# A change to a kernel

A Trainium2 kernel in Tile. Each change is traced through the code before it is run; then its result is given, and at the end why.

## The inputs

From the reference program:

~~~python
D_MODEL = 2048
BATCH = 1
SEQ = 256
DEPTH = 2
N_A_LAYERS = DEPTH // 2
N_B_LAYERS = DEPTH - N_A_LAYERS
EPS = 1e-6
GLA_HEADS = 4
GLA_DK = D_MODEL // 2 // GLA_HEADS
GLA_DV = D_MODEL // GLA_HEADS
GLA_GATE_RANK = 16
GLA_GATE_TAU = 16.0
GLA_CHUNK = 64
GLA_QK_W = GLA_HEADS * GLA_DK
GLA_V_W = GLA_HEADS * GLA_DV
GLA_IN_W = 2 * GLA_QK_W + 2 * GLA_V_W + GLA_GATE_RANK
SB_HEADS = 16
SB_HEAD_DIM = D_MODEL // SB_HEADS
SB_W = SB_HEADS * SB_HEAD_DIM
SB_BLOCK = 128
D_FF = -(-8 * D_MODEL // (3 * 256)) * 256
kernel_name = "yoco_gla_stick_breaking_hybrid"
_drawn_inputs = setup_inputs
def setup_inputs(seed: int = 0) -> dict:
    key = jax.random.key(seed)
    ks = jax.random.split(key, 20)
    f32 = jnp.float32
    def nrm(k, shape, fan_in):
        return jax.random.normal(k, shape, f32) * (fan_in ** -0.5)
    def gain(k, shape):
        return 1.0 + 0.01 * jax.random.normal(k, shape, f32)
    return {
        "x": jax.random.normal(ks[0], (BATCH, SEQ, D_MODEL), f32),
        "attn_norm_w": gain(ks[1], (DEPTH, D_MODEL)),
        "ffn_norm_w": gain(ks[2], (DEPTH, D_MODEL)),
        "gla_w_in": nrm(ks[3], (N_A_LAYERS, D_MODEL, GLA_IN_W), D_MODEL),
        "gla_w_gate_up": nrm(ks[4], (N_A_LAYERS, GLA_GATE_RANK, GLA_QK_W), GLA_GATE_RANK),
        "gla_b_gate": 0.1 * jax.random.normal(ks[5], (N_A_LAYERS, GLA_QK_W), f32),
        "gla_gnorm_w": gain(ks[6], (N_A_LAYERS, GLA_DV)),
        "gla_w_out": nrm(ks[7], (N_A_LAYERS, GLA_V_W, D_MODEL), GLA_V_W),
        "kv_norm_w": gain(ks[8], (D_MODEL,)),
        "sb_w_kv": nrm(ks[9], (D_MODEL, 2 * SB_W), D_MODEL),
        "sb_w_q": nrm(ks[10], (N_B_LAYERS, D_MODEL, SB_W), D_MODEL),
        "sb_w_out": nrm(ks[11], (N_B_LAYERS, SB_W, D_MODEL), SB_W),
        "ffn_w_gate_up": nrm(ks[12], (DEPTH, D_MODEL, 2 * D_FF), D_MODEL),
        "ffn_w_down": nrm(ks[13], (DEPTH, D_FF, D_MODEL), D_FF),
        "final_norm_w": gain(ks[14], (D_MODEL,)),
    }
def setup_inputs(seed=0):
    import zlib
    import numpy as np
    out = dict(_drawn_inputs(seed))
    spreads = {}
    factors = {'attn_norm_w': 4.212,
     'ffn_norm_w': 18.287,
     'gla_gnorm_w': 22.982,
     'kv_norm_w': 187.646,
     'final_norm_w': 173.097}
    for name, (base, spread) in spreads.items():
        noise = np.random.default_rng([zlib.crc32(name.encode()), seed]).standard_normal(out[name].shape)
        drawn = base * np.exp(spread * noise) if base else spread * noise
        out[name] = __import__('jax').numpy.asarray(drawn.astype(out[name].dtype))
    for name, factor in factors.items():
        out[name] = (out[name] * factor).astype(out[name].dtype)
    return out
~~~

## The kernel

This version passes the check below.

~~~python
from contextlib import ExitStack
import concourse.bass as bass
import concourse.tile as tile
from concourse import mybir
from concourse._compat import with_exitstack
from concourse.masks import make_identity
F32 = mybir.dt.float32
F32R = mybir.dt.float32r
I32 = mybir.dt.int32
U8 = mybir.dt.uint8
AF = mybir.ActivationFunctionType
ALU = mybir.AluOpType
PSUM = bass.MemoryType.PSUM
P = 128
D = 2048
S = 256
NT = S // P
KD = D // P
NB = 512
NCB = D // NB
EPS = 1e-6
GH = 4
GDK = 256
GDV = 512
GKT = GH * GDK // P
TAU = 16.0
RANK = 16
QKW = GH * GDK
VW = GH * GDV
GIN = 2 * QKW + 2 * VW + RANK
SH = 16
HD = 128
DFF = 5632
LEVELS = (128, 64, 32, 16, 8, 4, 2, 1)
NEG = -1.0e30
PASSES = ((0, 1, 2, 3), (4, 5, 6, 7), (8, 9, 10))
@with_exitstack
def trunk_kernel(
    ctx: ExitStack,
    tc: tile.TileContext,
    x: bass.AP,
    attn_norm_w: bass.AP,
    ffn_norm_w: bass.AP,
    gla_w_in: bass.AP,
    gla_w_gate_up: bass.AP,
    gla_b_gate: bass.AP,
    gla_gnorm_w: bass.AP,
    gla_w_out: bass.AP,
    kv_norm_w: bass.AP,
    sb_w_kv: bass.AP,
    sb_w_q: bass.AP,
    sb_w_out: bass.AP,
    ffn_w_gate_up: bass.AP,
    ffn_w_down: bass.AP,
    final_norm_w: bass.AP,
    out: bass.AP,
):
    nc = tc.nc
    v, a, pe, g = nc.vector, nc.scalar, nc.tensor, nc.gpsimd
    const = ctx.enter_context(tc.tile_pool(name="const", bufs=1))
    xt = ctx.enter_context(tc.tile_pool(name="xt", bufs=2))
    wraw = ctx.enter_context(tc.tile_pool(name="wraw", bufs=4))
    wsp = ctx.enter_context(tc.tile_pool(name="wsp", bufs=3))
    stat = ctx.enter_context(tc.tile_pool(name="stat", bufs=2))
    ps_acc = ctx.enter_context(tc.tile_pool(name="ps_acc", bufs=4, space=PSUM))
    ps_tr = ctx.enter_context(tc.tile_pool(name="ps_tr", bufs=2, space=PSUM))
    ps_x = ctx.enter_context(tc.tile_pool(name="ps_x", bufs=2, space=PSUM))
    h = const.tile([P, NT, D], F32, name="h")
    def load_x(nb):
        for t in range(NT):
            nc.sync.dma_start(h[:, t, nb * NB : (nb + 1) * NB], x[t * P : (t + 1) * P, nb * NB : (nb + 1) * NB])
    ident = const.tile([P, P], F32, name="ident")
    make_identity(nc, ident)
    ones = const.tile([P, P], F32, name="ones")
    g.memset(ones, 1.0)
    neg_half = const.tile([P, NT], F32, name="neg_half")
    g.memset(neg_half, -0.5)
    rows = (("attn0", attn_norm_w[0], 16), ("ffn0", ffn_norm_w[0], 16), ("kv", kv_norm_w, 16), ("attn1", attn_norm_w[1], 16),
            ("ffn1", ffn_norm_w[1], 16), ("gnorm", gla_gnorm_w, 4), ("bgate", gla_b_gate, 8))
    gains = const.tile([P, sum(n for _, _, n in rows)], F32, name="gains")
    col = {}
    def load_gains(rows, at, name, eng=nc.sync):
        n_rows = sum(n for _, _, n in rows)
        gains_in = const.tile([n_rows, P], F32, name=name)
        o = 0
        for key, src, n in rows:
            eng.dma_start(gains_in[o : o + n, :], src.rearrange("(n p) -> n p", p=P))
            col[key] = at + o
            o += n
        gps = ps_tr.tile([P, 512], F32, name="tr")
        pe.transpose(gps[:, :n_rows], gains_in, ident[:n_rows, :n_rows])
        v.tensor_copy(gains[:, at : at + n_rows], gps[:, :n_rows])
    def gain(key, k):
        return gains[:, col[key] + k : col[key] + k + 1]
    def load_w(ap, k0, nk, c0, ncol, dst=None):
        raw = wraw.tile([P, 1024], F32, name="raw")
        hi, lo = dst or (wsp.tile([P, 1024], F32R, name="hi"), wsp.tile([P, 1024], F32R, name="lo"))
        n = nk * ncol
        nc.sync.dma_start(
            raw[:, :n].rearrange("p (k c) -> p k c", k=nk),
            ap[k0 * P : (k0 + nk) * P, c0 : c0 + ncol].rearrange("(k p) c -> p k c", p=P),
        )
        a.copy(hi[:, :n], raw[:, :n])
        v.tensor_tensor(lo[:, :n], raw[:, :n], hi.bitcast(F32)[:, :n], ALU.subtract)
        return (hi[:, :n].rearrange("p (k c) -> p k c", k=nk), lo[:, :n].rearrange("p (k c) -> p k c", k=nk))
    def gemm_tok(w_ap, kt, lhs, c0, evac, k_row0=0, before=None):
        acc = [ps_acc.tile([P, NB], F32, name="acc") for _ in range(NT)]
        k0 = 0
        while k0 < kt:
            nk = 1 if before is not None and k0 < 2 else 2
            hi, lo = load_w(w_ap, k_row0 + k0, nk, c0, NB)
            if before is not None:
                before(k0)
            for j in range(nk):
                k = k0 + j
                for t in range(NT):
                    xh, xl = lhs(k, t)
                    for n, (l, r) in enumerate(((xh, hi), (xh, lo), (xl, hi))):
                        pe.matmul(acc[t], l, r[:, j, :], start=(k == 0 and n == 0), stop=(k == kt - 1 and n == 2))
            k0 += nk
        for t in range(NT):
            evac(t, acc[t])
    def gemm_tok_in_turn(w_ap, kt, lhs, c0, evac, k_row0):
        wh, wl = (w.rearrange("p (n a) c -> p n (a c)", n=4) for w in xt_pair())
        parts = []
        for i, k0 in enumerate(range(0, kt, 2)):
            parts.append(load_w(w_ap, k_row0 + k0, 2, c0, NB, (wh[:, i, :], wl[:, i, :]) if i < 4 else None))
        for t in range(NT):
            acc = ps_acc.tile([P, NB], F32, name="acc")
            for k in range(kt):
                xh, xl = lhs(k, t)
                hi, lo = (w[:, k % 2, :] for w in parts[k // 2])
                for n, (l, r) in enumerate(((xh, hi), (xh, lo), (xl, hi))):
                    pe.matmul(acc, l, r, start=(k == 0 and n == 0), stop=(k == kt - 1 and n == 2))
            evac(t, acc)
    def gemm_col(w_ap, c0, nct, rhs, evac):
        nk = 1024 // (nct * P)
        acc = [ps_acc.tile([P, NB], F32, name="acc") for _ in range(nct)]
        for k0 in range(0, KD, nk):
            hi, lo = load_w(w_ap, k0, nk, c0, nct * P)
            for j in range(nk):
                xh, xl = rhs(k0 + j)
                for c in range(nct):
                    cs = slice(c * P, (c + 1) * P)
                    first, last = k0 + j == 0, k0 + j == KD - 1
                    pe.matmul(acc[c][:, :S], hi[:, j, cs], xh, start=first, stop=False)
                    pe.matmul(acc[c][:, :S], hi[:, j, cs], xl, start=False, stop=False)
                    pe.matmul(acc[c][:, :S], lo[:, j, cs], xh, start=False, stop=last)
        for c in range(nct):
            evac(c, acc[c][:, :S])
    def xt_pair():
        return xt.tile([P, KD, S], F32R, name="xth"), xt.tile([P, KD, S], F32R, name="xtl")
    def split_scaled(dst_h, dst_l, src, scale):
        a.mul(dst_h, src, scale)
        v.scalar_tensor_tensor(dst_l, src, scale, dst_h.bitcast(F32), ALU.mult, ALU.subtract)
    def make_xt(src, nb, dsts):
        for j0 in (0, 2):
            tp = ps_tr.tile([P, 512], F32, name="tr")
            for j in (j0, j0 + 1):
                for t in range(NT):
                    o = (j - j0) * S + t * P
                    pe.transpose(tp[:, o : o + P], src(t)[:, j * P : (j + 1) * P], ident)
            for j in (j0, j0 + 1):
                k = nb * 4 + j
                for key, kk, xh, xl in dsts:
                    split_scaled(xh[:, k, :], xl[:, k, :], tp[:, (j - j0) * S : (j - j0 + 1) * S], gain(key, kk + (j if key == "gnorm" else k)))
    def sumsq(ss, src):
        junk = stat.tile([P, NB], F32, name="junk")
        a.activation(junk, src, AF.Square, accum_out=ss)
    def inv_rms(ss, n, name):
        nt = ss.shape[1]
        s = stat.tile([P, nt], F32, name=f"{name}_s")
        v.tensor_reduce(s, ss, axis=mybir.AxisListType.X, op=ALU.add)
        v.tensor_scalar(s, s, 1.0 / n, EPS, ALU.mult, ALU.add)
        r = stat.tile([P, nt], F32, name=f"{name}_r")
        g.tensor_tensor(r, s, neg_half[:, :nt], ALU.pow)
        return r
    def along_tokens(r, name):
        dg = stat.tile([P, NT, P], F32, name="diag", bufs=1)
        bp = ps_tr.tile([P, 512], F32, name="tr")
        for t in range(NT):
            v.tensor_scalar(dg[:, t, :], ident, r[:, t : t + 1], None, ALU.mult)
            pe.matmul(bp[:, t * P : (t + 1) * P], ones, dg[:, t, :], start=True, stop=True)
        b = stat.tile([P, S], F32, name=name, bufs=1)
        v.tensor_copy(b, bp[:, :S])
        return b
    def norm_block(ss, nb, dsts):
        for t in range(NT):
            sumsq(ss[:, t, nb : nb + 1], h[:, t, nb * NB : (nb + 1) * NB])
        make_xt(lambda t: h[:, t, nb * NB : (nb + 1) * NB], nb, dsts)
    def residual_gemm(w_ap, kt, lhs, k_row0, after=None, after_tile=None):
        for nb in range(NCB):
            def evac(t, acc, nb=nb):
                hs = h[:, t, nb * NB : (nb + 1) * NB]
                v.tensor_tensor(hs, acc, hs, ALU.add)
                if after_tile is not None:
                    after_tile(nb, t)
            if after_tile is not None and nb == NCB - 1:
                gemm_tok_in_turn(w_ap, kt, lhs, nb * NB, evac, k_row0)
            else:
                gemm_tok(w_ap, kt, lhs, nb * NB, evac, k_row0)
            if after is not None:
                after(nb)
    def ffn(layer, xh, xl, r, **after):
        w_gu, w_dn = ffn_w_gate_up[layer], ffn_w_down[layer]
        lhs = lambda k, t: (xh[:, k, t * P : (t + 1) * P], xl[:, k, t * P : (t + 1) * P])
        with tc.tile_pool(name=f"ffn{layer}", bufs=2) as fp:
            for blocks in PASSES:
                hid = []
                for b in blocks:
                    hh = fp.tile([P, 4, S], F32R, name="hid_h", bufs=4)
                    hl = fp.tile([P, 4, S], F32R, name="hid_l", bufs=4)
                    hid.append((hh, hl))
                    sg = [fp.tile([P, NB], F32, name="sg", bufs=4) for _ in range(NT)]
                    def evac_gate(t, acc, sg=sg):
                        a.activation(sg[t], acc, AF.Silu, scale=r[:, t : t + 1])
                    def evac_up(t, acc, sg=sg, hh=hh, hl=hl):
                        v.scalar_tensor_tensor(sg[t], acc, r[:, t : t + 1], sg[t], ALU.mult, ALU.mult)
                        tp = ps_tr.tile([P, 512], F32, name="tr")
                        for j in range(4):
                            pe.transpose(tp[:, j * P : (j + 1) * P], sg[t][:, j * P : (j + 1) * P], ident)
                        tv = tp.rearrange("p (j c) -> p j c", j=4)
                        ts = slice(t * P, (t + 1) * P)
                        a.copy(hh[:, :, ts], tv)
                        v.tensor_tensor(hl[:, :, ts], tv, hh.bitcast(F32)[:, :, ts], ALU.subtract)
                    gemm_tok(w_gu, KD, lhs, b * NB, evac_gate)
                    gemm_tok(w_gu, KD, lhs, DFF + b * NB, evac_up)
                def hid_lhs(k, t, hid=hid):
                    hh, hl = hid[k // 4]
                    ts = slice(t * P, (t + 1) * P)
                    return hh[:, k % 4, ts], hl[:, k % 4, ts]
                residual_gemm(w_dn, 4 * len(blocks), hid_lhs, blocks[0] * 4, **(after if blocks is PASSES[-1] else {}))
    w_in = gla_w_in[0]
    ah, al = xt_pair()
    a_rhs = lambda k: (ah[:, k, :], al[:, k, :])
    a_lhs = lambda k, t: (ah[:, k, t * P : (t + 1) * P], al[:, k, t * P : (t + 1) * P])
    oh, ol = xt_pair()
    load_gains(rows[:1], 0, "gains_a", a)
    load_x(0)
    with tc.tile_pool(name="gla", bufs=1) as gp:
        rg = gp.tile([P, NT, VW], F32, name="rg")
        ss = stat.tile([P, NT, NCB], F32, name="ss")
        r0 = None
        def first(k0):
            nonlocal r0
            nb = k0 // 4
            if k0 % 4 == 0:
                make_xt(lambda t: h[:, t, nb * NB : (nb + 1) * NB], nb, [("attn0", 0, ah, al)])
                if nb + 1 < NCB:
                    load_x(nb + 1)
                else:
                    load_gains(rows[1:], rows[0][2], "gains_b")
            if k0 in (8, 14):
                for b in ((0, 1) if k0 == 8 else (2, 3)):
                    for t in range(NT):
                        sumsq(ss[:, t, b : b + 1], h[:, t, b * NB : (b + 1) * NB])
            if k0 == 14:
                r0 = inv_rms(ss, D, "n")
        def r_block(nb, before=None):
            def evac_r(t, acc):
                a.mul(rg[:, t, nb * NB : (nb + 1) * NB], acc, r0[:, t : t + 1])
            gemm_tok(w_in, KD, a_lhs, 2 * QKW + VW + nb * NB, evac_r, before=before)
        r_block(0, first)
        r0_bc = along_tokens(r0, "r_bc")
        rq_bc = stat.tile([P, S], F32, name="rq_bc", bufs=1)
        v.tensor_scalar(rq_bc, r0_bc, GDK**-0.5, None, ALU.mult)
        HP = P // 2
        mk = gp.tile([P, len(LEVELS) - 1, HP], U8, name="mk")
        mf = gp.tile([P, HP], F32, name="mf")
        for n, m in enumerate(LEVELS[1:]):
            g.memset(mf, 1.0)
            blk = mf.rearrange("p (b c) -> p b c", c=m)
            g.affine_select(blk, blk, [[-2 * m, HP // m], [0, m]], ALU.is_ge, 0.0, base=0, channel_multiplier=1)
            g.affine_select(blk, blk, [[2 * m, HP // m], [0, m]], ALU.is_ge, 0.0, base=m - 1, channel_multiplier=-1)
            v.tensor_copy(mk[:, n, :], mf)
        mk_d = gp.tile([P, P], U8, name="mk_d")
        v.tensor_copy(mk_d, ident)
        tc.keep_in_program_order(a.preload_act_table_set("natural_log_exp_and_others"))
        gl = gp.tile([P, S], F32, name="gl")
        def evac_gl(c, acc):
            v.tensor_tensor(gl, acc, r0_bc, ALU.mult)
        gemm_col(w_in, GIN - P, 1, a_rhs, evac_gl)
        wgu = gp.tile([P, QKW], F32, name="wgu", tag="vt", bufs=2)
        g.memset(wgu, 0.0)
        nc.sync.dma_start(wgu[P - RANK : P, :], gla_w_gate_up[0])
        B = gp.tile([P, GKT, S], F32, name="B")
        ab = gp.tile([P, GKT, S], F32, name="lev", bufs=2)
        for k0 in range(0, GKT, 2):
            up = ps_x.tile([P, 512], F32, name="px")
            for j in (0, 1):
                k = k0 + j
                us = up[:, j * S : (j + 1) * S]
                pe.matmul(us, wgu[:, k * P : (k + 1) * P], gl, start=True, stop=True)
            for j in (0, 1):
                k = k0 + j
                us = up[:, j * S : (j + 1) * S]
                a.activation(ab[:, k, :], us, AF.Abs, bias=gain("bgate", k))
                v.tensor_scalar(B[:, k, :], us, gain("bgate", k), 0.0, ALU.add, ALU.min)
        a.activation(ab, ab, AF.Exp, scale=-1.0)
        a.activation(ab, ab, AF.Ln, bias=1.0)
        for k in range(GKT):
            v.tensor_tensor_scan(B[:, k, :], B[:, k, :], ab[:, k, :], 0.0, ALU.add, ALU.subtract)
        qt = gp.tile([P, GKT, S], F32, name="qt")
        kt = gp.tile([P, GKT, S], F32, name="kt")
        for dst, c0, sc in ((qt, 0, rq_bc), (kt, QKW, r0_bc)):
            for pr in range(GKT // 2):
                def evac_qk(c, acc, dst=dst, pr=pr, sc=sc):
                    v.tensor_tensor(dst[:, 2 * pr + c, :], acc, sc, ALU.mult)
                gemm_col(w_in, c0 + pr * 2 * P, 2, a_rhs, evac_qk)
        sc_in = gp.tile([P, GH, NT, P], F32, name="sc_in")
        sc_x = gp.tile([P, GH, P], F32, name="sc_x")
        v.memset(sc_in, 0.0)
        def level(n, m):
            if m:
                lev = gp.tile([P, GKT, S], F32, name="lev", bufs=2)
                two = lambda z, m=m: z.rearrange("p k (b c) -> p (k b) c", c=2 * m)
                Bv, lv, qv, kv = two(B), two(lev), two(qt), two(kt)
                nblk = GKT * S // (2 * m)
                v.tensor_tensor(lv, Bv, Bv[:, :, m - 1 : m].broadcast_to([P, nblk, 2 * m]), ALU.subtract)
                a.activation(lv[:, :, m:], lv[:, :, m:], AF.Exp, scale=1.0 / TAU)
                a.activation(lv[:, :, :m], lv[:, :, :m], AF.Exp, scale=-1.0 / TAU)
                v.tensor_tensor(lv[:, :, m:], lv[:, :, m:], qv[:, :, m:], ALU.mult)
                v.tensor_tensor(lv[:, :, :m], lv[:, :, :m], kv[:, :, :m], ALU.mult)
                lk, lq = lev, lev
            else:
                lk, lq = kt, qt
            if m == P:
                sp = ps_x.tile([P, 512], F32, name="px")
                for hd in range(GH):
                    for j in (0, 1):
                        pe.matmul(sp[:, hd * P : (hd + 1) * P], lk[:, 2 * hd + j, 0:P], lq[:, 2 * hd + j, P:S], start=j == 0, stop=j == 1)
                v.tensor_copy(sc_x, sp.rearrange("p (h c) -> p h c", h=GH))
                return
            if m:
                sp = ps_x.tile([P, 512], F32, name="px")
                for x8 in range(GH * NT):
                    hd, ts = x8 // NT, slice(x8 % NT * P, (x8 % NT + 1) * P)
                    for j in (0, 1):
                        later = lq[:, 2 * hd + j, ts].rearrange("p (b c) -> p b c", c=2 * m)[:, :, m:]
                        pe.matmul(sp[:, x8 * HP : (x8 + 1) * HP], lk[:, 2 * hd + j, ts], later, start=j == 0, stop=j == 1)
                v.copy_predicated(
                    sc_in.rearrange("p h t (b c) -> p (h t) b c", c=2 * m)[:, :, :, m:],
                    mk[:, n - 1 : n, :].rearrange("p x (b c) -> p x b c", c=m).broadcast_to([P, GH * NT, HP // m, m]),
                    sp.rearrange("p (x b c) -> p x b c", x=GH * NT, c=m),
                )
                return
            for h0 in (0, 2):
                sp = ps_x.tile([P, 512], F32, name="px")
                for x4 in range(4):
                    hd, ts = h0 + x4 // NT, slice(x4 % NT * P, (x4 % NT + 1) * P)
                    for j in (0, 1):
                        pe.matmul(sp[:, x4 * P : (x4 + 1) * P], lk[:, 2 * hd + j, ts], lq[:, 2 * hd + j, ts], start=j == 0, stop=j == 1)
                v.copy_predicated(
                    sc_in[:, h0 : h0 + 2].rearrange("p h t c -> p (h t) c"),
                    mk_d.rearrange("p (x c) -> p x c", x=1).broadcast_to([P, 4, P]),
                    sp.rearrange("p (x c) -> p x c", x=4),
                )
        levels = list(enumerate(LEVELS + (0,)))
        for nb in range(1, GH):
            for n, m in levels[(nb - 1) * 2 : nb * 2]:
                level(n, m)
            r_block(nb)
        for n, m in levels[(GH - 1) * 2 :]:
            level(n, m)
        a.activation(rg, rg, AF.Silu)
        for hd in range(GH):
            vt = gp.tile([P, NT, GDV], F32, name="vt", tag="vt", bufs=2)
            def evac_v(t, acc, vt=vt):
                a.mul(vt[:, t, :], acc, r0[:, t : t + 1])
            gemm_tok(w_in, KD, a_lhs, 2 * QKW + hd * NB, evac_v)
            og = [gp.tile([P, GDV], F32, name="og", bufs=2) for _ in range(NT)]
            sso = stat.tile([P, NT, 1], F32, name="sso")
            ops = []
            for t in range(NT):
                op = ps_x.tile([P, 512], F32, name="px")
                if t == 1:
                    pe.matmul(op, sc_x[:, hd, :], vt[:, 0, :], start=True, stop=False)
                pe.matmul(op, sc_in[:, hd, t, :], vt[:, t, :], start=t == 0, stop=True)
                sumsq(sso[:, t, :], op)
                ops.append(op)
            ro = inv_rms(sso, GDV, "o")
            for t in range(NT):
                v.scalar_tensor_tensor(og[t], ops[t], ro[:, t : t + 1], rg[:, t, hd * NB : (hd + 1) * NB], ALU.mult, ALU.mult)
            make_xt(lambda t, og=og: og[t], hd, [("gnorm", 0, oh, ol)])
    lhs_of = lambda xh, xl: (lambda k, t: (xh[:, k, t * P : (t + 1) * P], xl[:, k, t * P : (t + 1) * P]))
    fh, fl = xt_pair()
    ss = stat.tile([P, NT, NCB], F32, name="ss")
    residual_gemm(gla_w_out[0], KD, lhs_of(oh, ol), 0, lambda nb, ss=ss: norm_block(ss, nb, [("ffn0", 0, fh, fl)]))
    r1 = inv_rms(ss, D, "n")
    kh, kl = xt_pair()
    qh, ql = xt_pair()
    ss = stat.tile([P, NT, NCB], F32, name="ss")
    ffn(0, fh, fl, r1, after=lambda nb, ss=ss: norm_block(ss, nb, [("kv", 0, kh, kl), ("attn1", 0, qh, ql)]))
    r2 = inv_rms(ss, D, "n")
    r2_bc = along_tokens(r2, "r_bc")
    rq_bc = stat.tile([P, S], F32, name="rq_bc", bufs=1)
    v.tensor_scalar(rq_bc, r2_bc, HD**-0.5, None, ALU.mult)
    k_lhs = lhs_of(kh, kl)
    oh, ol = xt_pair()
    with tc.tile_pool(name="sb", bufs=1) as sp_:
        tc.keep_in_program_order(a.preload_act_table_set("natural_log_exp_and_others"))
        upto = sp_.tile([P, P], F32, name="upto")
        g.memset(upto, 1.0)
        g.affine_select(upto, upto, [[-1, P]], ALU.is_ge, 0.0, base=0, channel_multiplier=1)
        tri_r = sp_.tile([P, P], F32R, name="tri_r")
        v.tensor_copy(tri_r, upto)
        ones_r = sp_.tile([P, P], F32R, name="ones_r")
        v.tensor_copy(ones_r, ones)
        ZA, ZW = 2 * S, 3 * S
        pen = sp_.tile([P, ZW], F32, name="pen")
        g.memset(pen, 0.0)
        for o in (0, S, ZA, ZA + P):
            g.affine_select(pen[:, o : o + P], pen[:, o : o + P], [[1, P]], ALU.is_gt, NEG, base=0, channel_multiplier=-1)
        vv = sp_.tile([P, NT, D], F32, name="vv")
        for nb in range(NCB):
            def evac_v(t, acc, nb=nb):
                a.mul(vv[:, t, nb * NB : (nb + 1) * NB], acc, r2[:, t : t + 1])
            gemm_tok(sb_w_kv, KD, k_lhs, D + nb * NB, evac_v)
        kk = sp_.tile([P, SH, S], F32, name="kk")
        for pr in range(SH // 2):
            def evac_k(c, acc, pr=pr):
                v.tensor_tensor(kk[:, 2 * pr + c, :], acc, r2_bc, ALU.mult)
            gemm_col(sb_w_kv, pr * 2 * P, 2, lambda k: (kh[:, k, :], kl[:, k, :]), evac_k)
        def attend(pr, qp):
            za = ps_x.tile([P, 512], F32, name="px")
            zb = ps_x.tile([P, 512], F32, name="px")
            for c in (0, 1):
                pe.matmul(za[:, c * S : (c + 1) * S], kk[:, 2 * pr + c, 0:P], qp[:, c, :], start=True, stop=True)
                pe.matmul(zb[:, c * P : (c + 1) * P], kk[:, 2 * pr + c, P:S], qp[:, c, P:S], start=True, stop=True)
            z = sp_.tile([P, ZW], F32, name="z", bufs=2)
            v.tensor_tensor(z[:, :ZA], za, pen[:, :ZA], ALU.add)
            v.tensor_tensor(z[:, ZA:], zb[:, :S], pen[:, ZA:], ALU.add)
            e = sp_.tile([P, ZW], F32, name="e", bufs=2)
            a.activation(e, z, AF.Abs)
            a.activation(e, e, AF.Exp, scale=-1.0)
            a.activation(e, e, AF.Ln, bias=1.0)
            v.scalar_tensor_tensor(e, z, 0.0, e, ALU.max, ALU.add)
            fh_ = sp_.tile([P, ZW], F32R, name="fh", bufs=2)
            fl_ = sp_.tile([P, ZW], F32R, name="fl", bufs=2)
            a.copy(fh_, e)
            v.tensor_tensor(fl_, e, fh_.bitcast(F32), ALU.subtract)
            ca = ps_x.tile([P, 512], F32, name="px")
            cb = ps_x.tile([P, 512], F32, name="px")
            pe.matmul(ca, tri_r, fh_[:, :ZA], start=True, stop=False)
            pe.matmul(ca, tri_r, fl_[:, :ZA], start=False, stop=False)
            pe.matmul(cb[:, :S], tri_r, fh_[:, ZA:], start=True, stop=False)
            pe.matmul(cb[:, :S], tri_r, fl_[:, ZA:], start=False, stop=True)
            late = ca.rearrange("p (c t) -> p c t", c=2)[:, :, P:S]
            pe.matmul(late, ones_r, fh_[:, ZA:].rearrange("p (c t) -> p c t", c=2), start=False, stop=False)
            pe.matmul(late, ones_r, fl_[:, ZA:].rearrange("p (c t) -> p c t", c=2), start=False, stop=True)
            v.tensor_tensor(z[:, :ZA], z[:, :ZA], ca, ALU.subtract)
            v.tensor_tensor(z[:, ZA:], z[:, ZA:], cb[:, :S], ALU.subtract)
            a.activation(z, z, AF.Exp)
            op = ps_tr.tile([P, 512], F32, name="tr")
            for c in (0, 1):
                hs = slice((2 * pr + c) * HD, (2 * pr + c + 1) * HD)
                pe.matmul(op[:, c * S : (c + 1) * S], vv[:, 0, hs], z[:, c * S : (c + 1) * S], start=True, stop=False)
                pe.matmul(op[:, c * S + P : (c + 1) * S], vv[:, 1, hs], z[:, ZA + c * P : ZA + (c + 1) * P], start=False, stop=True)
            o2 = op.rearrange("p (c t) -> p c t", c=2)
            a.copy(oh[:, 2 * pr : 2 * pr + 2, :], o2)
            v.tensor_tensor(ol[:, 2 * pr : 2 * pr + 2, :], o2, oh.bitcast(F32)[:, 2 * pr : 2 * pr + 2, :], ALU.subtract)
        for pr in range(SH // 2):
            qp = sp_.tile([P, 2, S], F32, name="qp", bufs=2)
            def evac_q(c, acc, qp=qp):
                v.tensor_tensor(qp[:, c, :], acc, rq_bc, ALU.mult)
            gemm_col(sb_w_q[0], pr * 2 * P, 2, lambda k: (qh[:, k, :], ql[:, k, :]), evac_q)
            attend(pr, qp)
    fh, fl = xt_pair()
    ss = stat.tile([P, NT, NCB], F32, name="ss")
    residual_gemm(sb_w_out[0], KD, lhs_of(oh, ol), 0, lambda nb, ss=ss: norm_block(ss, nb, [("ffn1", 0, fh, fl)]))
    r3 = inv_rms(ss, D, "n")
    ss = stat.tile([P, NT, NCB], F32, name="ss")
    late = ctx.enter_context(tc.tile_pool(name="late", bufs=1))
    fw = late.tile([P, D], F32, name="fw")
    a.dma_start(fw, final_norm_w.rearrange("(o d) -> o d", o=1).broadcast_to([P, D]))
    def last(nb, t):
        hs = lambda b: h[:, t, b * NB : (b + 1) * NB]
        fs = lambda b: fw[:, b * NB : (b + 1) * NB]
        sumsq(ss[:, t, nb : nb + 1], hs(nb))
        if nb + 1 < NCB:
            v.tensor_tensor(hs(nb), hs(nb), fs(nb), ALU.mult)
            return
        r = inv_rms(ss[:, t : t + 1, :], D, "y")
        for b in range(NCB):
            if b == NCB - 1:
                v.scalar_tensor_tensor(hs(b), hs(b), r, fs(b), ALU.mult, ALU.mult)
            elif b % 2:
                a.mul(hs(b), hs(b), r)
            else:
                v.tensor_scalar(hs(b), hs(b), r, None, ALU.mult)
            nc.sync.dma_start(out[t * P : (t + 1) * P, b * NB : (b + 1) * NB], hs(b))
    ffn(1, fh, fl, r3, after_tile=last)
_INS = ['x', 'attn_norm_w', 'ffn_norm_w', 'gla_w_in', 'gla_w_gate_up', 'gla_b_gate', 'gla_gnorm_w', 'gla_w_out',
        'kv_norm_w', 'sb_w_kv', 'sb_w_q', 'sb_w_out', 'ffn_w_gate_up', 'ffn_w_down', 'final_norm_w']
def build(tc, aps):
    d = dict(zip(_INS, aps))
    d['x'] = d['x'].rearrange("b s d -> (b s) d")
    d['gla_b_gate'] = d['gla_b_gate'].rearrange("l d -> (l d)")
    d['gla_gnorm_w'] = d['gla_gnorm_w'].rearrange("l d -> (l d)")
    trunk_kernel(tc, *[d[n] for n in _INS], aps[-1].rearrange("b s d -> (b s) d"))
def kernel(**inputs):
    import numpy as _np
    import concourse.bacc as _bacc
    import concourse.tile as _tile
    from concourse import mybir as _mybir
    from concourse.bass_utils import run_bass_kernel_spmd as _run
    nc = _bacc.Bacc("TRN2", target_bir_lowering=False, num_devices=1)
    arrays, args = {}, []
    for name in _INS:
        arr = _np.ascontiguousarray(inputs[name])
        arrays[f"in_{name}_dram"] = arr
        args.append(nc.dram_tensor(f"in_{name}_dram", arr.shape, _mybir.dt.from_np(arr.dtype), kind="ExternalInput").ap())
    args.append(nc.dram_tensor("out_0_dram", (1, S, D), _mybir.dt.from_np(_np.dtype("float32")), kind="ExternalOutput").ap())
    with _tile.TileContext(nc, schedule_with_timeline_sim=True) as tc:
        build(tc, args)
    r = _run(nc, [arrays], core_ids=[0])
    return r.results[0]["out_0_dram"]
~~~

## The check

Each version is built for the chip and then run in the instruction-level simulator with its race detector on. The run must end, and the outputs must be finite and agree with the reference within bounds. A version can fail by a data race, a semaphore race, a deadlock, NaN or inf, wrong values, a read of memory that it has not written, or a refusal by the build. The simulator fills memory that was never written with NaN and refuses most reads of bytes that still belong to an earlier tile. Tile gives a tile its slot at its first write; tiles of one tag take their slots in the order in which the code first writes them, while other ready work may be reordered; a deadlock over slots is found when the kernel is built.

## Change 1, to the kernel above

~~~diff
--- before.py
+++ after.py
@@ -121,7 +121,7 @@
         for t in range(NT):
             evac(t, acc[t])
     def gemm_tok_in_turn(w_ap, kt, lhs, c0, evac, k_row0):
-        wh, wl = (w.rearrange("p (n a) c -> p n (a c)", n=4) for w in xt_pair())
+        wh, wl = (w.rearrange("p (n a) s c -> p n (a s c)", n=8)[:, i : i + 4] for w in xt_pair()[2:] for i in (0, 4))
         parts = []
         for i, k0 in enumerate(range(0, kt, 2)):
             parts.append(load_w(w_ap, k_row0 + k0, 2, c0, NB, (wh[:, i, :], wl[:, i, :]) if i < 4 else None))
@@ -133,23 +133,28 @@
                 for n, (l, r) in enumerate(((xh, hi), (xh, lo), (xl, hi))):
                     pe.matmul(acc, l, r, start=(k == 0 and n == 0), stop=(k == kt - 1 and n == 2))
             evac(t, acc)
-    def gemm_col(w_ap, c0, nct, rhs, evac):
+    def gemm_col(w_ap, c0, nct, xhl, dst, scale):
         nk = 1024 // (nct * P)
         acc = [ps_acc.tile([P, NB], F32, name="acc") for _ in range(nct)]
         for k0 in range(0, KD, nk):
             hi, lo = load_w(w_ap, k0, nk, c0, nct * P)
             for j in range(nk):
-                xh, xl = rhs(k0 + j)
+                both = xhl[:, k0 + j].rearrange("p s c -> p (s c)")
+                first, last = k0 + j == 0, k0 + j == KD - 1
                 for c in range(nct):
                     cs = slice(c * P, (c + 1) * P)
-                    first, last = k0 + j == 0, k0 + j == KD - 1
-                    pe.matmul(acc[c][:, :S], hi[:, j, cs], xh, start=first, stop=False)
-                    pe.matmul(acc[c][:, :S], hi[:, j, cs], xl, start=False, stop=False)
-                    pe.matmul(acc[c][:, :S], lo[:, j, cs], xh, start=False, stop=last)
+                    if not last:
+                        pe.matmul(acc[c], hi[:, j, cs], both, start=first, stop=False)
+                    pe.matmul(acc[c][:, :S], lo[:, j, cs], xhl[:, k0 + j, 0, :], start=False, stop=False)
+                    if last:
+                        pe.matmul(acc[c], hi[:, j, cs], both, start=False, stop=True)
         for c in range(nct):
-            evac(c, acc[c][:, :S])
+            a.copy(dst[:, c, :], acc[c][:, S:])
+            v.tensor_tensor(dst[:, c, :], acc[c][:, :S], dst[:, c, :], ALU.add)
+        g.tensor_tensor(dst, dst, scale.rearrange("p (n c) -> p n c", n=1).broadcast_to([P, nct, S]), ALU.mult)
     def xt_pair():
-        return xt.tile([P, KD, S], F32R, name="xth"), xt.tile([P, KD, S], F32R, name="xtl")
+        t = xt.tile([P, KD, 2, S], F32R, name="xhl")
+        return t[:, :, 0, :], t[:, :, 1, :], t
     def split_scaled(dst_h, dst_l, src, scale):
         a.mul(dst_h, src, scale)
         v.scalar_tensor_tensor(dst_l, src, scale, dst_h.bitcast(F32), ALU.mult, ALU.subtract)
@@ -231,10 +236,9 @@
                     return hh[:, k % 4, ts], hl[:, k % 4, ts]
                 residual_gemm(w_dn, 4 * len(blocks), hid_lhs, blocks[0] * 4, **(after if blocks is PASSES[-1] else {}))
     w_in = gla_w_in[0]
-    ah, al = xt_pair()
-    a_rhs = lambda k: (ah[:, k, :], al[:, k, :])
+    ah, al, ahl = xt_pair()
     a_lhs = lambda k, t: (ah[:, k, t * P : (t + 1) * P], al[:, k, t * P : (t + 1) * P])
-    oh, ol = xt_pair()
+    oh, ol, _ = xt_pair()
     load_gains(rows[:1], 0, "gains_a", a)
     load_x(0)
     with tc.tile_pool(name="gla", bufs=1) as gp:
@@ -276,10 +280,8 @@
         mk_d = gp.tile([P, P], U8, name="mk_d")
         v.tensor_copy(mk_d, ident)
         tc.keep_in_program_order(a.preload_act_table_set("natural_log_exp_and_others"))
-        gl = gp.tile([P, S], F32, name="gl")
-        def evac_gl(c, acc):
-            v.tensor_tensor(gl, acc, r0_bc, ALU.mult)
-        gemm_col(w_in, GIN - P, 1, a_rhs, evac_gl)
+        gl = gp.tile([P, 1, S], F32, name="gl")
+        gemm_col(w_in, GIN - P, 1, ahl, gl, r0_bc)
         wgu = gp.tile([P, QKW], F32, name="wgu", tag="vt", bufs=2)
         g.memset(wgu, 0.0)
         nc.sync.dma_start(wgu[P - RANK : P, :], gla_w_gate_up[0])
@@ -290,7 +292,7 @@
             for j in (0, 1):
                 k = k0 + j
                 us = up[:, j * S : (j + 1) * S]
-                pe.matmul(us, wgu[:, k * P : (k + 1) * P], gl, start=True, stop=True)
+                pe.matmul(us, wgu[:, k * P : (k + 1) * P], gl[:, 0, :], start=True, stop=True)
             for j in (0, 1):
                 k = k0 + j
                 us = up[:, j * S : (j + 1) * S]
@@ -304,9 +306,7 @@
         kt = gp.tile([P, GKT, S], F32, name="kt")
         for dst, c0, sc in ((qt, 0, rq_bc), (kt, QKW, r0_bc)):
             for pr in range(GKT // 2):
-                def evac_qk(c, acc, dst=dst, pr=pr, sc=sc):
-                    v.tensor_tensor(dst[:, 2 * pr + c, :], acc, sc, ALU.mult)
-                gemm_col(w_in, c0 + pr * 2 * P, 2, a_rhs, evac_qk)
+                gemm_col(w_in, c0 + pr * 2 * P, 2, ahl, dst[:, 2 * pr : 2 * pr + 2, :], sc)
         sc_in = gp.tile([P, GH, NT, P], F32, name="sc_in")
         sc_x = gp.tile([P, GH, P], F32, name="sc_x")
         v.memset(sc_in, 0.0)
@@ -383,12 +383,12 @@
                 v.scalar_tensor_tensor(og[t], ops[t], ro[:, t : t + 1], rg[:, t, hd * NB : (hd + 1) * NB], ALU.mult, ALU.mult)
             make_xt(lambda t, og=og: og[t], hd, [("gnorm", 0, oh, ol)])
     lhs_of = lambda xh, xl: (lambda k, t: (xh[:, k, t * P : (t + 1) * P], xl[:, k, t * P : (t + 1) * P]))
-    fh, fl = xt_pair()
+    fh, fl, _ = xt_pair()
     ss = stat.tile([P, NT, NCB], F32, name="ss")
     residual_gemm(gla_w_out[0], KD, lhs_of(oh, ol), 0, lambda nb, ss=ss: norm_block(ss, nb, [("ffn0", 0, fh, fl)]))
     r1 = inv_rms(ss, D, "n")
-    kh, kl = xt_pair()
-    qh, ql = xt_pair()
+    kh, kl, khl = xt_pair()
+    qh, ql, qhl = xt_pair()
     ss = stat.tile([P, NT, NCB], F32, name="ss")
     ffn(0, fh, fl, r1, after=lambda nb, ss=ss: norm_block(ss, nb, [("kv", 0, kh, kl), ("attn1", 0, qh, ql)]))
     r2 = inv_rms(ss, D, "n")
@@ -396,7 +396,7 @@
     rq_bc = stat.tile([P, S], F32, name="rq_bc", bufs=1)
     v.tensor_scalar(rq_bc, r2_bc, HD**-0.5, None, ALU.mult)
     k_lhs = lhs_of(kh, kl)
-    oh, ol = xt_pair()
+    oh, ol, _ = xt_pair()
     with tc.tile_pool(name="sb", bufs=1) as sp_:
         tc.keep_in_program_order(a.preload_act_table_set("natural_log_exp_and_others"))
         upto = sp_.tile([P, P], F32, name="upto")
@@ -418,9 +418,7 @@
             gemm_tok(sb_w_kv, KD, k_lhs, D + nb * NB, evac_v)
         kk = sp_.tile([P, SH, S], F32, name="kk")
         for pr in range(SH // 2):
-            def evac_k(c, acc, pr=pr):
-                v.tensor_tensor(kk[:, 2 * pr + c, :], acc, r2_bc, ALU.mult)
-            gemm_col(sb_w_kv, pr * 2 * P, 2, lambda k: (kh[:, k, :], kl[:, k, :]), evac_k)
+            gemm_col(sb_w_kv, pr * 2 * P, 2, khl, kk[:, 2 * pr : 2 * pr + 2, :], r2_bc)
         def attend(pr, qp):
             za = ps_x.tile([P, 512], F32, name="px")
             zb = ps_x.tile([P, 512], F32, name="px")
@@ -461,11 +459,9 @@
             v.tensor_tensor(ol[:, 2 * pr : 2 * pr + 2, :], o2, oh.bitcast(F32)[:, 2 * pr : 2 * pr + 2, :], ALU.subtract)
         for pr in range(SH // 2):
             qp = sp_.tile([P, 2, S], F32, name="qp", bufs=2)
-            def evac_q(c, acc, qp=qp):
-                v.tensor_tensor(qp[:, c, :], acc, rq_bc, ALU.mult)
-            gemm_col(sb_w_q[0], pr * 2 * P, 2, lambda k: (qh[:, k, :], ql[:, k, :]), evac_q)
+            gemm_col(sb_w_q[0], pr * 2 * P, 2, qhl, qp, rq_bc)
             attend(pr, qp)
-    fh, fl = xt_pair()
+    fh, fl, _ = xt_pair()
     ss = stat.tile([P, NT, NCB], F32, name="ss")
     residual_gemm(sb_w_out[0], KD, lhs_of(oh, ol), 0, lambda nb, ss=ss: norm_block(ss, nb, [("ffn1", 0, fh, fl)]))
     r3 = inv_rms(ss, D, "n")
~~~

### Trace

1. The diff, hunk by hunk.
 - `gemm_tok_in_turn`: `wh, wl` become two halves of one `xhl` tile, cut into eight runs.
 - `gemm_col`: new signature `(…, xhl, dst, scale)`. One 512-wide matmul of `hi` against high and low parts together, one 256-wide matmul for `lo`. Evacuation becomes ScalarE copy, VectorE add, GpSimd multiply. Touches all 512 columns of a `ps_acc` bank.
 - `xt_pair`: one tile `[P, KD, 2, S]`, tag `xhl`, in place of tags `xth` and `xtl`; returns two views and the tile.
 - First callers: `ah, al, ahl` and `oh, ol, _`; `a_rhs` is removed.
 - `gl` becomes `[P, 1, S]`, read as `gl[:, 0, :]`; `evac_gl` goes.
 - `qt`/`kt` and `kk` are passed as `dst` slices and `qp` as a whole tile; `evac_qk`, `evac_k`, `evac_q` go.
 - The other `xt_pair` unpackings gain a third name.

2. `gemm_tok_in_turn`. The tile is `[128, 16, 2, 256]`; `"p (n a) s c -> p n (a s c)"` with n=8 gives a=2, and `(a s c)` = 2·2·256 = 1024 with strides 512, 256, 1, which merge into one run. `xt_pair()[2:]` holds one element, and `i in (0, 4)` yields exactly two slices, runs 0–3 and 4–7, so the unpacking succeeds. The last pass has 3 blocks, kt=12, hence six parts: i=0..3 take `wh[:, i, :]` and `wl[:, i, :]`, each `[128, 1024]`, and i=4, 5 take `wsp` tiles (bufs=3). `n` in `load_w` is 2·512 = 1024. The halves are disjoint, so nothing overwrites a part. Closed.

3. Does the merged tag still fit, and do its slots turn over? Old space: two tags × 2 × 16·256·4 = 64 KiB. New: 2 × 16·2·256·4 = 64 KiB. No growth. In first-write order the tiles are: 1 = a, 2 = o, 3 = f, 4 = k, 5 = q, 6 = o, 7 = f, 8 = in-turn weights. Each tile waits for the one two earlier.
 - 3 waits for 1: `ah` is last read by `gemm_tok(w_in, KD, a_lhs, 2 * QKW + hd * NB, evac_v)` at hd=3, ahead of the `norm_block` that writes `fh`.
 - 4 waits for 2: `oh` is last read by the `gla_w_out` GEMM, before `ffn(0…)`.
 - 5 waits for 3: `qh` is first written in `after(0)` of the last pass. `fh`'s last reads are that pass's gate and up GEMMs, which come before `residual_gemm`; that GEMM reads `hid` only.
 - 6 waits for 4: `oh` is written in `attend(0, …)`, after the `kk` loop has finished with `khl`.
 - 7 waits for 5: `qhl` is last read at pr=7.
 - 8 waits for 6: `oh` is last read by the `sb_w_out` GEMM.

 No tile waits on a reader that needs it in turn. No cycle of slots.

4. `gemm_col` matmuls. `both = xhl[:, k0 + j].rearrange("p s c -> p (s c)")` is `[128, 512]`, contiguous: columns 0–255 the high part, 256–511 the low part. The Trainium skill's TensorE page gives 128×512 as the moving limit for all dtypes and one bank per output; 512 fp32 fill one bank exactly. Both operands are F32R, as in `gemm_tok`.
 - k=0: `hi·both` with `start=True` clears the bank's bits and writes all 512 columns. Then `lo·xh`, `start=False`, adds into columns 0–255, whose bits are set.
 - k=7: `hi·both` adds across 512, `lo·xh` adds across 256.
 - k=15: `if not last` skips the first, `lo·xh` adds, then `hi·both` with `stop=True` covers the whole bank.

 Is anything dropped or doubled at k=15? The two `if` guards are complementary, so `hi·both` runs once. With nct=1, nk=8, k0=0 and 8; with nct=2, nk=4, k0=0, 4, 8, 12; in both, only k=0 has `first` and only k=15 has `last`. Are two groups open in one bank? `acc[0]` and `acc[1]` are separate tiles of one bank each. Columns 0–255 hold hi·xh + lo·xh and columns 256–511 hold hi·xl; their sum is the old three-term result.

5. Evacuation. `a.copy(dst[:, c, :], acc[c][:, S:])` reads PSUM into SBUF on ScalarE. `v.tensor_tensor(dst[:, c, :], acc[c][:, :S], dst[:, c, :], ALU.add)` has one PSUM input, within the limit on the PSUM page of the Trainium skill, and one SBUF input at partition 0. Could ScalarE and VectorE collide in the bank? The add reads the `dst` bytes that the copy writes, so Tile orders it behind the copy's completion. The add is in place, element on element. The next start into that bank waits for release of `acc` by both readers.

6. The GpSimd multiply. `dst` is SBUF in every call (`gl`, `qt`, `kt`, `kk`, `qp`), and `scale` is `r0_bc`, `rq_bc` or `r2_bc`, SBUF tiles from `stat`; so no PSUM operand reaches GpSimd. Is the broadcast legal? `scale.rearrange("p (n c) -> p n c", n=1)` is `[P, 1, S]`, and `.broadcast_to([P, nct, S])` gives step 0 over nct=1 or 2, a read only. Shapes agree: `dst` is `[P, nct, S]`. All are F32. Each Q7 core works on its own 16 partitions, and the producer is VectorE, a cross-engine edge that Tile waits on. Both `dst[:, c, :]` writes precede the multiply of the whole `dst`. Multiplication distributes over the sum as before, so values hold to rounding.

7. Scales and lifetimes. `rq_bc` and `r_bc` are bufs=1. `r0_bc` is last read by the `kt` calls' GpSimd op; the second `r_bc` is written after `ffn(0…)`. In the attention part `rq_bc` was rebound before the `qp` loop, so `qp` gets HD**-0.5 and r2, as intended. `kk` gets `r2_bc`; `qt` gets `rq_bc` and `kt` gets `r0_bc` from the tuple.

8. `gl`. `gl[:, 0, :]` is `[P, S]`, the same 1 KiB. All 128 rows are written by the copy, add and multiply, so the rows that meet the zeros of `wgu` are finite. Closed by `pe.matmul(us, wgu[…], gl[:, 0, :], …)`.

9. The views. `t[:, :, 0, :]` is `[P, 16, 256]` with step 512 per k. `xh[:, k, :]` and `xl[:, k, :]` are 256 contiguous elements in different halves of row k, so `split_scaled` writes disjoint bytes; all 32 halves are filled before a `gemm_col` reads `both`. `first` fills `ah`/`al` for k=0..15 during `r_block(0, first)`. `oh.bitcast(F32)[:, 2 * pr : 2 * pr + 2, :]` is now a bitcast of a strided view instead of a whole tile. Does it go wrong? F32R and F32 have the same 4-byte size, so no step or count needs to change; the slice is `[P, 2, 256]`, step 512, matching `o2`. The builder's code for it is not printed; a same-size view has nothing to refuse in the printed lines.

10. Names left over. `a_rhs` has no remaining use; every `gemm_col` call has the new six arguments; all seven two-name unpackings were changed to three. The ScalarE page says copy is in every table set, so the added `a.copy` calls after `preload_act_table_set` cannot read a missing function.

11. Weighing. No fault survives. The riskiest new access is the 512-wide accumulation mixed with a 256-wide one in a single bank. It is closed by `start=first` on the full-width matmul, which alone clears and sets all 512 columns first. What remains open is the strided `bitcast` of step 9, whose builder code is not shown. The forecast is that the version builds, ends and agrees with the reference.

Verdict before the run: it passes the check (chance of passing: 90 in 100).

### Result

The version passed the check.

## Why change 1 passed

A near version was refused by the build:

~~~text
ValueError: Not enough space for pool "gla" with 75.8125 kb per partition, max_allocated=0 in MemoryType.SB. There was 73.9375 kb per partition left
  Pool allocated at kernel.py:245
  line 512, in kernel: build(tc, args)
  line 497, in build: trunk_kernel(tc, *[d[n] for n in _INS], aps[-1].rearrange("b s d -> (b s) d"))
~~~

From that version to this one:

~~~diff
--- before.py
+++ after.py
@@ -149,9 +149,8 @@
                     if last:
                         pe.matmul(acc[c], hi[:, j, cs], both, start=False, stop=True)
-        part = stat.tile([P, 2, S], F32, name="part")
         for c in range(nct):
-            a.copy(part[:, c, :], acc[c][:, S:])
-            v.tensor_tensor(part[:, c, :], acc[c][:, :S], part[:, c, :], ALU.add)
-        g.tensor_tensor(dst, part[:, :nct, :], scale.rearrange("p (n c) -> p n c", n=1).broadcast_to([P, nct, S]), ALU.mult)
+            a.copy(dst[:, c, :], acc[c][:, S:])
+            v.tensor_tensor(dst[:, c, :], acc[c][:, :S], dst[:, c, :], ALU.add)
+        g.tensor_tensor(dst, dst, scale.rearrange("p (n c) -> p n c", n=1).broadcast_to([P, nct, S]), ALU.mult)
     def xt_pair():
         t = xt.tile([P, KD, 2, S], F32R, name="xhl")
~~~

The easiest place to break was SBUF space. The near version staged the evacuation in `part = stat.tile([P, 2, S], F32, name="part")`. That is 2·256·4 = 2,048 bytes per partition, and `stat` has bufs=2, so 4 KiB. The build then found 73.9375 KiB left for pool "gla", which needs 75.8125: 1.875 KiB short. Taking the 4 KiB away leaves 77.9375 KiB, a margin of 2.125 KiB, if nothing else differs.

The line that keeps it right is `v.tensor_tensor(dst[:, c, :], acc[c][:, :S], dst[:, c, :], ALU.add)`: the partial sum lives in the destination, which exists anyway. The rest of the change adds no space. `xhl` takes 2·16·2·256·4 = 64 KiB, as `xth` and `xtl` did together, and `gl` stays 1 KiB.

Reusing `dst` is sound. The add reads what `a.copy` wrote, and the GpSimd multiply reads and writes all of `dst` after both adds; Tile orders these edges. VectorE has one PSUM input and GpSimd none, as the PSUM page requires. The deciding rule, that the pools must fit per partition, comes from the message.

On a chip. No chip run of this version is shown, and a pass in the simulator leaves that open.

The trace in hindsight. The forecast was right. Step 3 (64 KiB before and after) and step 8 (`gl`, "the same 1 KiB") close the growth, and step 5 finds the add in place "element on element". Steps 5 and 6 together settle the order of copy, add and multiply. What is missing is the margin: the trace never saw that a staging tile would have overrun pool "gla", and step 11 ranked the mixed 512 and 256 wide accumulation as riskiest instead. Step 9 left the builder's handling of the strided `bitcast` open and leaned on a guess; the pass settles that the build takes it and the values agree.

To carry over. When an evacuation gains an intermediate sum, check whether it lands in an existing destination or in a new pool tile; multiply a new tile with a tag of its own by its bufs (its own `bufs=` where given, else its pool's) and compare that with the space left for the pool opened later.
